# A change to a kernel

A Trainium2 kernel in Tile. Each change is traced through the code before it is run; then its result is given, and at the end why.

## The inputs

From the reference program:

~~~python
D_MODEL = 1024
BATCH = 1
SEQ = 512
DEPTH = 1
GRID_W = 64
CTX_LEN = 256
EPS = 1e-6
N_MOD = 6
HG_HEADS = 8
HG_DK = 128
HG_DV = 128
HG_WIDTH = HG_HEADS * HG_DK
HG_CHUNK = 32
CONV_WIDTH = D_MODEL
CONV_K = 3
N_HEADS = 16
N_KV_HEADS = 4
HEAD_DIM = 64
GQA_GROUP = N_HEADS // N_KV_HEADS
ATTN_WIDTH = N_HEADS * HEAD_DIM
KV_WIDTH = N_KV_HEADS * HEAD_DIM
Q_BLOCK = 128
ROPE_THETA = 10000.0
ATTN_SCALE = HEAD_DIM ** -0.5
N_BRANCHES = 3
IN_SPLITS = (HG_WIDTH,) * 5 + (CONV_WIDTH,) * 3 + (ATTN_WIDTH, KV_WIDTH, KV_WIDTH) + (D_MODEL,) * N_BRANCHES
IN_WIDTH = 5 * HG_WIDTH + 3 * CONV_WIDTH + ATTN_WIDTH + 2 * KV_WIDTH + N_BRANCHES * D_MODEL
N_EXPERTS = 16
EXPERT_FF = 1024
CAPACITY_FACTOR = 2
kernel_name = 'hybrid_diffusion_hgrn2_conv_gqa_ecmoe'
_drawn_inputs = setup_inputs
def setup_inputs(seed: int = 0) -> dict:
    key = jax.random.key(seed)
    ks = jax.random.split(key, 23)
    def nrm(k, shape, scale):
        return jax.random.normal(k, shape, jnp.float32) * scale
    return {
        'x': nrm(ks[0], (BATCH, SEQ, D_MODEL), 1.0),
        'c': nrm(ks[1], (BATCH, D_MODEL), 1.0),
        'ctx': nrm(ks[2], (BATCH, CTX_LEN, D_MODEL), 1.0),
        'c_ctx': nrm(ks[3], (D_MODEL,), 1.0),
        'ada_w': nrm(ks[4], (DEPTH, D_MODEL, N_MOD * D_MODEL), 0.5 * D_MODEL ** -0.5),
        'ada_b': nrm(ks[5], (DEPTH, N_MOD * D_MODEL), 0.02),
        'norm1_g': 1.0 + nrm(ks[6], (DEPTH, D_MODEL), 0.1),
        'norm2_g': 1.0 + nrm(ks[7], (DEPTH, D_MODEL), 0.1),
        'w_in': nrm(ks[8], (DEPTH, D_MODEL, IN_WIDTH), D_MODEL ** -0.5),
        'hg_lb_logits': nrm(ks[9], (DEPTH, 2, HG_WIDTH), 1.0),
        'hg_norm_g': 1.0 + nrm(ks[10], (DEPTH, HG_WIDTH), 0.1),
        'conv_w': nrm(ks[11], (DEPTH, CONV_K, CONV_WIDTH), CONV_K ** -0.5),
        'q_norm_g': 1.0 + nrm(ks[12], (DEPTH, HEAD_DIM), 0.1),
        'k_norm_g': 1.0 + nrm(ks[13], (DEPTH, HEAD_DIM), 0.1),
        'w_proj_a': nrm(ks[14], (DEPTH, HG_WIDTH, D_MODEL), HG_WIDTH ** -0.5),
        'w_proj_b': nrm(ks[15], (DEPTH, CONV_WIDTH, D_MODEL), CONV_WIDTH ** -0.5),
        'w_proj_c': nrm(ks[16], (DEPTH, ATTN_WIDTH, D_MODEL), ATTN_WIDTH ** -0.5),
        'w_out': nrm(ks[17], (DEPTH, D_MODEL, D_MODEL), D_MODEL ** -0.5),
        'router_w': nrm(ks[18], (DEPTH, D_MODEL, N_EXPERTS), D_MODEL ** -0.5),
        'w_gate': nrm(ks[19], (DEPTH, N_EXPERTS, D_MODEL, EXPERT_FF), D_MODEL ** -0.5),
        'w_up': nrm(ks[20], (DEPTH, N_EXPERTS, D_MODEL, EXPERT_FF), D_MODEL ** -0.5),
        'w_down': nrm(ks[21], (DEPTH, N_EXPERTS, EXPERT_FF, D_MODEL), EXPERT_FF ** -0.5),
        'final_norm_g': 1.0 + nrm(ks[22], (D_MODEL,), 0.1),
    }
def setup_inputs(seed=0):
    import zlib
    import numpy as np
    out = dict(_drawn_inputs(seed))
    spreads = {}
    factors = {'ctx': 7.296,
     'c_ctx': 3.165,
     'norm2_g': 3.078,
     'hg_norm_g': 4.908,
     'q_norm_g': 8.0,
     'k_norm_g': 8.0}
    for name, (base, spread) in spreads.items():
        noise = np.random.default_rng([zlib.crc32(name.encode()), seed]).standard_normal(out[name].shape)
        drawn = base * np.exp(spread * noise) if base else spread * noise
        out[name] = jnp.asarray(drawn.astype(out[name].dtype))
    for name, factor in factors.items():
        out[name] = (out[name] * factor).astype(out[name].dtype)
    return out
~~~

## The kernel

This version passes the check below. Parts that the changes do not touch are left out, as marked.

~~~python
from contextlib import ExitStack
import numpy as np
import concourse.bass as bass
import concourse.tile as tile
from concourse import mybir
F32 = mybir.dt.float32
F32R = mybir.dt.float32r
U8 = mybir.dt.uint8
AF = mybir.ActivationFunctionType
OP = mybir.AluOpType
AX = mybir.AxisListType
PSUM = bass.MemoryType.PSUM
D = 1024
S = 512
CT = 256
NT = CT + S
KC = D // 128
HEADS = 8
EPS = 1e-6
W_Q, W_ZF, W_ZB, W_I, W_G, W_P5, W_P6, W_P7 = (i * 1024 for i in range(8))
W_AQ = 8192
W_AK = 9216
W_AV = 9472
W_GATE = 9728
NE = 16
CAP = 64
RING = 20
LASTC = ((0, 256), (256, 256), (512, 256), (768, 128), (896, 128))
WARM = (0, 0, 2, 2, 2, 1, 1, 1)
WEND = 2
LATE = 2
ORDER = ("r6 r7 r8 r9 r10 r11 r12 r13 r19 a0 r0 r1 r2 r4 r18 r3 r5 r14 r15 r16 r17 b2 b0 b1").split()
MANUAL = {mybir.EngineType.SP, mybir.EngineType.PE}
NRAW = 2
AFTER = 2
LAG = 3
STEP = (7.0, 4.3)
AHEAD = 300
PTS = 6
def body(tc, x, ctx, cvec, ada_w, ada_b, ada_b0, n1g, n2g, hgn, convw, qg, kg, fng, w_in, w_pa, w_pb, w_pc, w_out,
# ... lines 41 to 43 left out
    def opn(name, side="left", space=None, bufs=1, **kw):
        e = ExitStack()
        if space is None:
            p = e.enter_context(tc.tile_pool(name=name, bufs=bufs, side=side, **kw))
        else:
            p = e.enter_context(tc.tile_pool(name=name, bufs=bufs, space=space, **kw))
        es.push(lambda *a, e=e: e.close())
        return p, e
    const, const_e = opn("const")
    ident = const.tile([128, 128], F32, name="ident")
    identr = const.tile([128, 128], F32R, name="identr")
    eps = const.tile([128, 1], F32, name="eps")
    idle = const.tile([128, 1], F32, name="idle")
    ones = const.tile([128, 128], F32, name="ones")
    gfc = const.tile([128, KC], F32, name="gfc")
    sc0 = const.tile([128, KC], F32, name="sc0")
    iota = const.tile([128, 68], F32, name="iota")
    vecs = const.tile([128, 8, 8], F32, name="vecs")
    ab = const.tile([128, 2, 2, 8], F32, name="ab")
    ab2 = const.tile([128, 2, 8], F32, name="ab2")
    adab = const.tile([128, 2, 8], F32, name="adab")
    sel = const.tile([128, NE], F32, name="sel")
    rt = const.tile([128, KC, NE], F32, name="rt")
    sso = const.tile([128, HEADS, 4], F32, name="sso")
    ps, ps_e = opn("ps", space=PSUM, bufs=2)
    def preload(sums):
        act.activation(idle, sums, AF.Sqrt)
    def split(hi, lo, src):
        act.activation(hi, src, AF.Copy)
        dve.tensor_sub(lo, src, hi)
# ... lines 74 to 85 left out
    ws, ws_e = opn("ws", bufs=2)
    oTp, oT_e = opn("oTp")
    oK = oTp.tile([128, 4, D], F32, name="oK")
    hlp, hl_e = opn("hlp")
    hH = hlp.tile([128, KC, S], F32R, name="hH")
    hL = hlp.tile([128, KC, S], F32R, name="hL")
    hcp, hc_e = opn("hcp")
    cH = hcp.tile([128, KC, CT], F32R, name="cH")
    cL = hcp.tile([128, KC, CT], F32R, name="cL")
    st, st_e = opn("st", side="right")
    cs = st.tile([128, KC, 2], F32, name="cs")
    sp.dma_start(cs, cvec)
    sc = st.tile([128, KC, 32], F32, name="sc")
    dve.memset(sc, 0.0)
    sg0 = st.tile([128, KC, 2], F32, name="sg0")
# ... lines 101 to 103 left out
    xin = st.tile([128, 6, D], F32, name="xin")
# ... lines 105 to 107 left out
    def wraw():
        return ws.tile([128, 2048], F32, name="raw", bufs=NRAW)
    ss = st.tile([128, 6], F32, name="ss")
    xnT = st.tile([128, KC, NT], F32, name="xnT")
    for t in range(6):
        junk = st.tile([128, D], F32, name="junk")
# ... lines 114 to 121 left out
    def adaw():
        turn[0] ^= 1
        return st.tile([128, 2048], F32, name="adaw", bufs=2) if turn[0] else wraw()
    def modulation(c):
# ... lines 126 to 129 left out
        p = ps.tile([128, 512], F32, name="d")
# ... lines 131 to 134 left out
        m = st.tile([128, 256], F32, name="mod", bufs=2)
# ... lines 136 to 142 left out
    def every2(v, k):
        o = k // 2 * 256 + k % 2
        return v[:, o:o + 255:2]
    def wblock(src, c0, n=256):
        raw = ws.tile([128, KC, n], F32, name="raw", bufs=NRAW)
        load = sp.dma_start(raw, src[:, c0:c0 + n].rearrange("(k p) n -> p k n", p=128))
        last_w.append(load)
        wh = ws.tile([128, KC, n], F32R, name="wh")
        wl = ws.tile([128, KC, n], F32R, name="wl")
        split(wh, wl, raw)
        return wh, wl
    def mm3_steps(p, lh, ll, rh, rl):
        for k in range(KC):
            pe.matmul(p, lh(k), rh(k), start=k == 0, stop=False)
            pe.matmul(p, lh(k), rl(k), start=False, stop=False)
            pe.matmul(p, ll(k), rh(k), start=False, stop=k == KC - 1)
            yield
    def mm3(*a):
        for _ in mm3_steps(*a):
            pass
    def cols(w, i):
        return (lambda k: w[0][:, k, i * 128:(i + 1) * 128]), (lambda k: w[1][:, k, i * 128:(i + 1) * 128])
    def lat_T(w, i, act_h=None, act_l=None):
        p = ps.tile([128, 512], F32, name="d")
        a, b = act_h if act_h is not None else hH, act_l if act_l is not None else hL
        mm3(p, *cols(w, i), lambda k: a[:, k], lambda k: b[:, k])
        return p
    def lat_T_steps(w, i):
        p = ps.tile([128, 512], F32, name="d")
        for _ in mm3_steps(p, *cols(w, i), lambda k: hH[:, k], lambda k: hL[:, k]):
            yield 2
        return p
    def ctx_T_steps(w, i):
        p = ps.tile([128, 512], F32, name="d")
        for _ in mm3_steps(p[:, :CT], *cols(w, i), lambda k: cH[:, k], lambda k: cL[:, k]):
            yield 1
        return p
    def tok(w, t, p):
        for _ in tok_steps(w, t, p):
            pass
    def tok_steps(w, t, p):
        h, l, o = (cH, cL, t * 128) if t < 2 else (hH, hL, (t - 2) * 128)
        return mm3_steps(p, lambda k: h[:, k, o:o + 128], lambda k: l[:, k, o:o + 128],
            lambda k: w[0][:, k], lambda k: w[1][:, k])
    pc, pc_e = opn("pc", space=PSUM, bufs=3)
    turns = 0
    for t0, n in ((0, 2), (2, 2), (4, 2)):
        for k in range(0, KC, 2):
            pt = pc.tile([128, 2, 2, 128], F32, name=("mi", "lv")[turns % 2])
# ... lines 192 to 200 left out
    pi = [pc.tile([128, 512], F32, name=n) for n in ("mi", "lv") for _ in range(3)]
    def first_block(k):
        for t in range(6):
            h_, l_, o = (cH, cL, t * 128) if t < 2 else (hH, hL, (t - 2) * 128)
            hs, ls = h_[:, k, o:o + 128], l_[:, k, o:o + 128]
            q = pi[t][:, :256]
            pe.matmul(q, hs, w[0][:, k], start=k == 0, stop=False)
            pe.matmul(q, hs, w[1][:, k], start=False, stop=False)
            pe.matmul(q, ls, w[0][:, k], start=False, stop=k == KC - 1)
    for k in range(KC):
# ... lines 211 to 213 left out
        for hi, lo, o, n, r in ((hH, hL, CT, S, 0), (cH, cL, 0, CT, 1)):
            hf = st.tile([128, S], F32, name="hf", bufs=4)
# ... lines 216 to 228 left out
    bT = bp.tile([128, KC, S], F32, name="bT")
    hg, hg_e = opn("hg", side="right", reuse_waits="tile")
    mkf = hg.tile([128, 8, 128], F32, name="mkf")
    sp.dma_start(mkf, masks_d)
    masks = hg.tile([128, 8, 128], U8, name="masks")
    pool.tensor_copy(masks, mkf)
    def hgrn_head(h, v, tt, kk, qq, qs):
        A = hg.tile([128, 4, 128], F32, name="A", bufs=2)
        ksum = hg.tile([128, S + 2], F32, name="kc", bufs=2)[:, 0:S]
        pool.tensor_add(ksum, kk[:, 0, CT:], kk[:, 1, CT:])
        p = pc.tile([128, 4, 128], F32, name="lv")
# ... lines 240 to 244 left out
        W = S
        qo = qq.offset
        for lv in range(7):
            m = 1 << lv
            def pairs(ap):
                return ap.rearrange("p (n two m) -> p n two m", two=2, m=m)
            kc = hg.tile([128, S + 2], F32, name="kc", bufs=2)[:, 0:S]
# ... lines 252 to 254 left out
            p = pc.tile([128, 4, 128], F32, name="lv")
# ... lines 256 to 276 left out
        for i0 in (0, 5):
            for j0, n in ((0, 4), (4, 1)):
                seg = order[i0 + j0:i0 + j0 + n]
                pk = pc.tile([128, 4, 128], F32, name="mi")
                for i, (d, c) in enumerate(seg):
                    pe.transpose(pk[:, i], kk[:, d, c * 128:(c + 1) * 128], ident)
                kt = hg.tile([128, 4, 128], F32, name="kt", bufs=1)
                act.activation(kt[:, :n], pk[:, :n], AF.Copy)
                pv = pc.tile([128, 4, 128], F32, name="mi")
                for i, (d, c) in enumerate(seg):
                    pe.matmul(pv[:, i], kt[:, i], v[:, c], start=True, stop=True)
                for i, (d, c) in enumerate(seg):
                    sn = hg.tile([128, 128], F32, name=f"S{d}", bufs=5)
# ... lines 290 to 298 left out
        po = pc.tile([128, 4, 128], F32, name="mi")
# ... lines 300 to 305 left out
        for c in range(4):
            jk = hg.tile([128, 128], F32, name="jk")
# ... lines 308 to 310 left out
    def pump(cost, every):
        due[0] += cost / every
        while due[0] >= 1.0 and chains:
            due[0] -= 1.0
            if next(chains[0], "end") == "end":
                chains.pop(0)
        due[0] = min(due[0], 1.0)
    def dense_head(h):
        r, i = divmod(h, 2)
        if i == 0:
            vs = [hg.tile([128, 6, 128], F32, name="v", bufs=3) for _ in range(2)]
            values_of[h], values_of[h + 1] = vs
            if r:
                w = wblock(w_in, W_I + r * 256)
                for t in range(0, 6, 2):
                    p = ps.tile([128, 2, 256], F32, name="d")
# ... lines 327 to 335 left out
        tt = hg.tile([128, 2, NT], F32, name="tt", bufs=3)
        kk = hg.tile([128, 2, NT], F32, name="kk", bufs=3)
        qq = hg.tile([128, 2, S], F32, name="qq", bufs=3)
# ... lines 339 to 348 left out
        qs = hg.tile([128, S], F32, name="qs", bufs=1)
# ... lines 350 to 357 left out
    def conv6(i, w):
        for c in range(2):
            p = yield from lat_T_steps(w, c)
            act.activation(bT[:, 2 * i + c], p, AF.Copy)
    def conv7(i, w, tmp, tag, bufs):
        for c in range(2):
            k = 2 * i + c
            p = yield from lat_T_steps(w, c)
            u = tmp.tile([128, S + 2], F32, name=tag, bufs=bufs)
            pool.memset(u[:, 0:1], 0.0)
            pool.memset(u[:, S + 1:S + 2], 0.0)
            dve.tensor_mul(u[:, 1:S + 1], p, bT[:, k])
            dve.tensor_scalar(bT[:, k], u[:, 0:S], vecs[:, 3, k:k + 1], None, op0=OP.mult)
            for j in (1, 2):
                dve.scalar_tensor_tensor(bT[:, k], u[:, j:j + S], vecs[:, 3 + j, k:k + 1], bT[:, k],
                                         op0=OP.mult, op1=OP.add)
    def conv5(i, w):
        for c in range(2):
            p = yield from lat_T_steps(w, c)
            dve.tensor_mul(bT[:, 2 * i + c], p, bT[:, 2 * i + c])
    def conv_items(i, tmp, tag, bufs):
        return [(W_P6 + i * 256, lambda w: conv6(i, w)), (W_P7 + i * 256, lambda w: conv7(i, w, tmp, tag, bufs)),
                (W_P5 + i * 256, lambda w: conv5(i, w))]
    class Filler:
        def __init__(self, items):
            self.items, self.cur, self.credit = list(items), None, 0.0
            self.w = wblock(w_in, self.items[0][0])
        def fill(self, amount):
            self.credit += amount
            while self.credit > 0 and (self.cur or self.items):
                if self.cur is None:
                    c0, fn = self.items.pop(0)
                    if c0 is None:
                        self.cur = fn()
                    else:
                        w = self.w
                        rest = [c for c, _ in self.items if c is not None]
                        self.w = wblock(w_in, rest[0]) if rest else None
                        self.cur = fn(w)
                try:
                    self.credit -= next(self.cur)
                except StopIteration:
                    self.cur = None
        def total(self):
            return sum(33 if c0 is not None else 3 for c0, _ in self.items)
        def drain(self):
            self.fill(1e9)
    early = Filler(conv_items(0, hg, "kc", 2) + conv_items(1, hg, "kc", 2))
    while chains:
        early.fill(1)
        pump(1, STEP[1])
    act.activation(sso, sso, AF.Sqrt, scale=1.0 / 128, bias=eps)
    dve.reciprocal(sso, sso)
    early.drain()
    hg_e.close()
    pc_e.close()
    cb, cb_e = opn("cb", side="right", reuse_waits="tile")
    cT = cb.tile([128, KC, S], F32, name="cT")
    kv, kv_e = opn("kv", side="right", reuse_waits="tile")
    kn = kv.tile([128, 6, 4, 64], F32, name="kn")
    va = kv.tile([128, 6, 256], F32, name="va")
    ropeq = kv.tile([128, 4, 4, 32], F32, name="ropeq")
    kt_, kt_e = opn("ktmp", side="right", reuse_waits="tile")
    cst = kt_.tile([128, 2, 4, 32], F32, name="cst")
    gq = kt_.tile([128, 64], F32, name="gq")
    gk = kt_.tile([128, 64], F32, name="gk")
    ropek = kt_.tile([128, 4, 4, 32], F32, name="ropek")
    act.dma_start(cst[:, 0], cos_d)
    act.dma_start(cst[:, 1], sin_d)
    act.dma_start(gq, bass.AP(tensor=qg.tensor, offset=qg.offset, ap=[[0, 128], [1, 64]]))
    act.dma_start(gk, bass.AP(tensor=kg.tensor, offset=kg.offset, ap=[[0, 128], [1, 64]]))
    dve.tensor_scalar(gq, gq, 0.125, None, op0=OP.mult)
    for tab, g in ((ropeq, gq), (ropek, gk)):
        for i, (cs_i, par) in enumerate(((0, 0), (1, 1), (1, 0), (0, 1))):
            dve.tensor_mul(tab[:, i], cst[:, cs_i], g[:, None, par::2].to_broadcast([128, 4, 32]))
    w = wblock(w_in, W_AK)
    kf = kt_.tile([128, 6, 4, 64], F32, name="kf")
    ssk = kt_.tile([128, 6, 4], F32, name="ssk")
    for t in range(0, 6, 2):
        p = ps.tile([128, 2, 256], F32, name="d")
        tok(w, t, p[:, 0])
        tok(w, t + 1, p[:, 1])
        act.activation(kf[:, t:t + 2].rearrange("p t h d -> p t (h d)"), p, AF.Copy)
        sq = kt_.tile([128, 2, 4, 64], F32, name="sq", bufs=2)
        act.activation(sq.rearrange("p t h d -> p t (h d)"), p, AF.Square)
        dve.tensor_reduce(ssk[:, t:t + 2], sq, axis=AX.X, op=OP.add)
    act.activation(ssk, ssk, AF.Sqrt, scale=1.0 / 64, bias=eps)
    dve.reciprocal(ssk, ssk)
    def rope(out_v, in_v, tab, nt, tmp, nh=4):
        shape = [128, nt, nh, 32]
        x1, x2 = in_v[:, :, :, 0::2], in_v[:, :, :, 1::2]
        tb = [tab[:, i][:, :, None, :].to_broadcast(shape) for i in range(4)]
        ta = [tmp.tile(shape, F32, name=f"rope{i}") for i in range(4)]
        dve.tensor_mul(ta[0], x1, tb[0])
        pool.tensor_mul(ta[1], x2, tb[1])
        dve.tensor_sub(out_v[:, :, :, 0:32], ta[0], ta[1])
        dve.tensor_mul(ta[2], x1, tb[2])
        pool.tensor_mul(ta[3], x2, tb[3])
        dve.tensor_add(out_v[:, :, :, 32:64], ta[2], ta[3])
    dve.tensor_mul(kf, kf, ssk[:, :, :, None].to_broadcast([128, 6, 4, 64]))
    for par in range(2):
        dve.tensor_mul(kn[:, 0:2, :, par * 32:par * 32 + 32], kf[:, 0:2, :, par::2],
                       gk[:, None, None, par::2].to_broadcast([128, 2, 4, 32]))
    rope(kn[:, 2:6], kf[:, 2:6], ropek, 4, kt_)
    w = wblock(w_in, W_AV)
    for t in range(0, 6, 2):
        p = ps.tile([128, 2, 256], F32, name="d")
        tok(w, t, p[:, 0])
        tok(w, t + 1, p[:, 1])
        act.activation(va[:, t:t + 2], p, AF.Copy)
    kt_e.close()
    hc_e.close()
    at, at_e = opn("at", side="right", reuse_waits="tile")
    psc, psc_e = opn("psc", space=PSUM, bufs=2)
    ksts, qsts, dens = {}, {}, {}
    def queries(g, w):
        kst = at.tile([128, 2, NT], F32R, name="kst", bufs=2)
        ksps = []
        for t0 in (0, 3):
            ksp = at.tile([128, 3, 2, 128], F32R, name="spl", bufs=2)
            src = kn[:, t0:t0 + 3, g, :]
            for r in range(2):
                act.activation(ksp[:, :, 0, r * 64:r * 64 + 64], src, AF.Copy)
                dve.tensor_sub(ksp[:, :, 1, r * 64:r * 64 + 64], src, ksp[:, :, 0, 0:64])
            ksps.append(ksp)
        qsps[g], qfs = [], []
        ssq = at.tile([128, 2, 2, 4], F32, name="ssq", bufs=2)
        def turn_keys(i):
            hl, j = divmod(i, 2)
            tp = psc.tile([128, 4, 128], F32R, name="tp")
            for t in range(3):
                pe.transpose(tp[:, t], ksps[j][:, t, hl], identr)
            act.activation(kst[:, hl, j * 384:j * 384 + 384], tp[:, 0:3].rearrange("p t c -> p (t c)").bitcast(F32),
                           AF.Copy)
        aside.extend([lambda i=i: turn_keys(i) for i in range(4)])
        for half in range(2):
            p = ps.tile([128, 2, 256], F32, name="d")
            for i in range(2):
                for _ in tok_steps(w, 2 + 2 * half + i, p[:, i]):
                    yield 1
            qf = at.tile([128, 2, 4, 64], F32, name="qf", bufs=2)
            qfs.append(qf)
            act.activation(qf.rearrange("p t h d -> p t (h d)"), p, AF.Copy)
            sq = at.tile([128, 2, 4, 64], F32, name="qsq")
            act.activation(sq.rearrange("p t h d -> p t (h d)"), p, AF.Square)
            dve.tensor_reduce(ssq[:, half], sq, axis=AX.X, op=OP.add)
        act.activation(ssq, ssq, AF.Sqrt, scale=1.0 / 64, bias=eps)
        dve.reciprocal(ssq, ssq)
        for half, qf in enumerate(qfs):
            dve.tensor_mul(qf, qf, ssq[:, half, :, :, None].to_broadcast([128, 2, 4, 64]))
            qo = at.tile([128, 2, 4, 64], F32, name="qsq")
            rope(qo, qf, ropeq[:, :, 2 * half:2 * half + 2], 2, at)
            qsp = at.tile([128, 2, 4, 128], F32R, name="spl", bufs=2)
            split(qsp[:, :, :, 0:64], qsp[:, :, :, 64:128], qo)
            qsps[g].append(qsp)
        ksts[g] = kst
    def turn_queries(g):
        qst = at.tile([128, 4, S], F32R, name="qst", bufs=2)
        def turn(half, hp):
            p = psc.tile([128, 4, 128], F32R, name="tp")
            for h2 in range(2):
                for t in range(2):
                    pe.transpose(p[:, 2 * h2 + t], qsps[g][half][:, t, 2 * hp + h2], identr)
            act.activation(qst[:, 2 * hp:2 * hp + 2, half * 256:half * 256 + 256],
                           p.rearrange("p (h t) c -> p h (t c)", t=2).bitcast(F32), AF.Copy)
            if half and hp:
                qsts[g] = qst
        aside.extend([lambda i=i: turn(i // 2, i % 2) for i in range(4)])
        return iter(())
    qsps, aside = {}, []
    units = [(g, hp, qt, hh) for g in range(4) for hp in range(2) for qt in range(4) for hh in range(2)]
    ev, pv, owed = {}, {}, []
    def scores(u):
        g, hp, qt, hh = units[u]
        if qt == 0 and hh == 0:
            dens[g, hp] = at.tile([128, 4, 2], F32, name="den", bufs=2)
        p = psc.tile([128, 2, 512], F32, name="sc")
        ql = qsts[g][:, 2 * hp + hh, qt * 128:qt * 128 + 128]
        for b, n in ((0, 512), (1, 256)):
            pe.matmul(p[:, b, :n], ql, ksts[g][:, 0, b * 512:b * 512 + n], start=True, stop=False)
            pe.matmul(p[:, b, :n], ql, ksts[g][:, 1, b * 512:b * 512 + n], start=False, stop=True)
        pf = p.rearrange("p a b -> p (a b)")[:, :NT]
        mx = at.tile([128, 1], F32, name="mx", bufs=4)
        dve.tensor_reduce(mx, pf, axis=AX.X, op=OP.max, negate=True)
        e = at.tile([128, NT], F32, name="e", bufs=2)
        act.activation(e, pf, AF.Exp, bias=mx, accum_out=dens[g, hp][:, qt, hh:hh + 1])
        ev[u] = e
    def turn_probs(u):
        e = ev.pop(u)
        pt = at.tile([128, 6, 128], F32, name="pt", bufs=PTS)
        for t0, n in ((0, 4), (4, 2)):
            tp = psc.tile([128, 4, 128], F32, name="tp")
            for t in range(n):
                pe.transpose(tp[:, t], e[:, (t0 + t) * 128:(t0 + t + 1) * 128], ident)
            if t0:
                dve.tensor_copy(pt[:, t0:t0 + n], tp[:, :n])
            else:
                act.activation(pt[:, t0:t0 + n], tp[:, :n], AF.Copy)
        pv[u] = pt
    def values(u):
        g, hp, qt, _ = units[u]
        av = psc.tile([128, 2, 128], F32, name="tp")
        for i, last in enumerate((u - 2, u)):
            pts = [pv.pop(last - 1), pv.pop(last)]
            for t in range(6):
                for hh in range(2):
                    pe.matmul(av[hh * 64:hh * 64 + 64, i], va[:, t, g * 64:g * 64 + 64], pts[hh][:, t],
                              start=t == 0, stop=t == 5)
        dve.tensor_copy(cT[:, 2 * g + hp, (qt - 1) * 128:(qt + 1) * 128], av.rearrange("p a b -> p (a b)"))
        if qt == 3:
            den = dens[g, hp]
            dve.reciprocal(den, den)
            rx = at.tile([128, 4, 2, 64], F32, name="rx")
            dve.tensor_copy(rx, den[:, :, :, None].to_broadcast([128, 4, 2, 64]))
            def divide():
                tp = psc.tile([128, 4, 128], F32, name="tp")
                for q in range(4):
                    pe.transpose(tp[:, q], rx[:, q].rearrange("p a b -> p (a b)"), ident)
                dve.tensor_mul(cT[:, 2 * g + hp], cT[:, 2 * g + hp], tp.rearrange("p a b -> p (a b)"))
            owed.append(divide)
    def q_items(g):
        return (W_AQ + g * 256, lambda w: queries(g, w)), (None, lambda: turn_queries(g))
    parts = []
    def early_part(c, w):
        it = c[1](w)
        parts.append(it)
        for _ in range(KC):
            yield next(it)
    def later_part():
        yield from parts.pop()
    c2, c3 = conv_items(2, at, "u", 1), conv_items(3, at, "u", 1)
    mm0, turn0 = q_items(0)
    first = Filler([mm0, c2[0], turn0])
    first.fill(33)
    for _ in range(4):
        first.fill(4)
        aside.pop(0)()
    first.drain()
    for _ in range(4):
        aside.pop(0)()
    fill_items = []
    for g, c in ((1, c2[1]), (2, c2[2]), (3, c3[0])):
        mm, turn = q_items(g)
        fill_items += [mm, (c[0], lambda w, c=c: early_part(c, w)), turn, (None, later_part)]
    fl = Filler(fill_items + c3[1:])
    def core(fn, u):
        with tc.high_priority(offset=AHEAD):
            fn(u)
    with tc.manual_schedule(engines=MANUAL):
        core(scores, 0)
        core(scores, 1)
        share = fl.total() / len(units)
        for u in range(len(units)):
            core(turn_probs, u)
            if u + 2 < len(units):
                while units[u + 2][0] not in qsts:
                    if aside:
                        aside.pop(0)()
                    fl.fill(1)
                core(scores, u + 2)
            fl.fill(share / 2)
            if owed:
                owed.pop()()
            elif aside:
                aside.pop(0)()
                fl.fill(1)
            if u % 4 == 0 and u:
                core(values, u - 1)
            fl.fill(share / 2)
        core(values, len(units) - 1)
        fl.fill(3)
        owed.pop()()
        fl.drain()
    at_e.close()
    kv_e.close()
    psc_e.close()
    pl, pl_e = opn("pl", space=PSUM, bufs=2)
    acp, ac_e = opn("acp", side="right", reuse_waits="tile")
    todo = [(g, k) for g in (1, 2) for k in range(KC)]
    accs = {}
    def by2(v):
        return v.rearrange("p (m q a) -> p m a q", q=128, a=2)
    def column(src, put, by=lambda v: v.rearrange("p (k q) -> p k q", q=128)):
        col = sgp.tile([128, KC], F32, name="col", bufs=2)
        for h in range(2):
            p = ps.tile([128, 512], F32, name="d")
            pe.matmul(p, ones, src[:, h * 512:(h + 1) * 512], start=True, stop=True)
            dg = sgp.tile([128, S], F32, name="sg").rearrange("p (k q) -> p k q", q=128)
            v = by(p)
            if len(v.shape) == 4:
                dve.tensor_mul(dg.rearrange("p (m a) q -> p m a q", a=2), v,
                               ident[:, None, None, :].to_broadcast([128, 2, 2, 128]))
            else:
                dve.tensor_mul(dg, v, ident[:, None, :].to_broadcast([128, 4, 128]))
            dve.tensor_reduce(col[:, 4 * h:4 * h + 4], dg, axis=AX.X, op=OP.add)
        put(col)
    def ada_more():
        if not todo:
            return
        g, k = todo.pop(0)
        w = wraw()
        sp.dma_start(w, ada_w[k * 128:(k + 1) * 128, g * 2048:(g + 1) * 2048])
        if k == 0:
            accs[g] = acp.tile([128, 2048], F32, name="acc")
            ab_r = acp.tile([1, 2048], F32, name="abr")
            act.dma_start(ab_r, ada_b[:, g].rearrange("o j n -> o (j n)"))
            dve.tensor_scalar(accs[g], w, sc0[:, k:k + 1], None, op0=OP.mult)
            dve.tensor_add(accs[g][0:1], accs[g][0:1], ab_r)
        else:
            dve.scalar_tensor_tensor(accs[g], w, sc0[:, k:k + 1], accs[g], op0=OP.mult, op1=OP.add)
        if k == KC - 1:
            lo, hi = accs[g][:, 0:1024], accs[g][:, 1024:2048]
            if g == 1:
                later.append(lambda: gate_rows(lo))
                later.append(lambda: column(hi, lambda p: dve.tensor_copy(ab2[:, 1], p), by2))
            else:
                later.append(lambda: column(lo, lambda p: dve.scalar_tensor_tensor(ab2[:, 0], p, 1.0, vecs[:, 1],
                                                                                  op0=OP.add, op1=OP.mult), by2))
                later.append(lambda: column(hi, lambda p: dve.tensor_copy(gfc, p)))
    def gate_rows(src):
        for h in range(2):
            p = ps.tile([128, 512], F32, name="d")
            pe.matmul(p, ones, src[:, h * 512:(h + 1) * 512], start=True, stop=True)
            act.activation(gb_a[:, h * 512:(h + 1) * 512], p, AF.Copy)
    later = []
    yp, y_e = opn("yp", reuse_waits="tile")
    y = yp.tile([128, KC, S], F32, name="y")
    brp, br_e = opn("brp", reuse_waits="tile", bufs=KC)
    sgp, sg_e = opn("sgp", reuse_waits="tile", bufs=2)
    gb_a = sgp.tile([128, D], F32, name="gb_a", bufs=1)
    def br_tiles(get):
        hs, ls = [], []
        for k in range(KC):
            h = brp.tile([128, S], F32R, name="brh")
            l = brp.tile([128, S], F32R, name="brl")
            split(h, l, get(k))
            hs.append(h)
            ls.append(l)
        return hs, ls
    def branch(b, w_p, get):
        hs = ls = None
        for j2 in range(4):
            wg = wblock(w_in, W_GATE + b * 1024 + j2 * 256)
            sgs = []
            for i in range(2):
                p = lat_T(wg, i)
                sg = sgp.tile([128, S], F32, name="sg")
                act.activation(sg, p, AF.Sigmoid)
                sgs.append(sg)
            if hs is None:
                hs, ls = br_tiles(get)
            wp = wblock(w_p, j2 * 256)
            ada_more()
            ada_more()
            for i in range(2):
                j = 2 * j2 + i
                p = ps.tile([128, 512], F32, name="d")
                mm3(p, *cols(wp, i), lambda k: hs[k], lambda k: ls[k])
                if b == 2:
                    dve.tensor_mul(y[:, j], p, sgs[i])
                else:
                    dve.tensor_mul(sgs[i], p, sgs[i])
                    pool.tensor_add(y[:, j], y[:, j], sgs[i])
            while later:
                later.pop(0)()
    branch(2, w_pc, lambda k: cT[:, k])
    branch(1, w_pb, lambda k: bT[:, k])
    ac_e.close()
    cb_e.close()
    b_e.close()
    xp, xp_e = opn("xp", side="right", reuse_waits="tile")
    x1 = xp.tile([128, 4, D], F32, name="x1")
    gsp, gs_e = opn("gsp", side="right", reuse_waits="tile")
    gs = gsp.tile([128, HEADS, S], F32, name="gs")
    for j2 in range(4):
        w = wblock(w_in, W_G + j2 * 256)
        for i in range(2):
            h = 2 * j2 + i
            p = lat_T(w, i)
            sg = sgp.tile([128, S], F32, name="sg")
            act.activation(sg, p, AF.Sigmoid)
            dve.tensor_mul(gs[:, h], sg, p)
    def a_lat(h):
        v = oK[:, :, h * 128:(h + 1) * 128]
        dve.tensor_mul(v, v, sso[:, h, :, None].to_broadcast([128, 4, 128]))
        p = pl.tile([128, 4, 128], F32, name="tp")
        for c in range(4):
            pe.transpose(p[:, c], v[:, c], ident)
        dve.scalar_tensor_tensor(gs[:, h], p.rearrange("p a b -> p (a b)"), vecs[:, 2, h:h + 1], gs[:, h],
                                 op0=OP.mult, op1=OP.mult)
        return gs[:, h]
    branch(0, w_pa, a_lat)
    pl_e.close()
    gs_e.close()
    wo, wo_e = opn("wo", side="right", reuse_waits="tile")
    def spread(col, dst, tmp):
        for h in range(2):
            p = ps.tile([128, 4, 128], F32, name="d")
            dg = tmp.tile([128, 4, 128], F32, name="oh", bufs=2)
            dve.tensor_mul(dg, ident[:, None, :].to_broadcast([128, 4, 128]),
                           col[:, 4 * h:4 * h + 4, None].to_broadcast([128, 4, 128]))
            for c in range(4):
                pe.matmul(p[:, c], ones, dg[:, c], start=True, stop=True)
            act.activation(dst[:, h * 512:(h + 1) * 512], p.rearrange("p a b -> p (a b)"), AF.Copy)
    ysplit = br_tiles(lambda k: y[:, k])
    ssp = wo.tile([128, 4, 4], F32, name="ssp")
    ss2 = xp.tile([128, 4], F32, name="ss2")
    facts = xp.tile([128, 4, NE + 2], F32, name="aff")
    aff = facts[:, :, :NE]
    dram, dram_e = opn("xd", space=bass.MemoryType.DRAM)
    xd = dram.tile([S, D], F32, name="xd")
    ra = wo.tile([128, KC, 32], F32, name="ra")
    dve.memset(ra, 0.0)
    dve.tensor_mul(ra[:, :, :NE], rt, ab2[:, 0, :, None].to_broadcast([128, KC, NE]))
    rk = wo.tile([128, NE, KC], F32, name="rk")
    dve.tensor_mul(rk, rt.rearrange("p k e -> p e k"), ab2[:, 1, None, :].to_broadcast([128, NE, KC]))
    rs = wo.tile([128, NE], F32, name="rs")
    dve.tensor_reduce(rs, rk, axis=AX.X, op=OP.add)
    rb = wo.tile([128, NE], F32, name="rb")
    pb = ps.tile([128, 512], F32, name="d")
    pe.matmul(pb[:, :NE], ones, rs, start=True, stop=True)
    dve.tensor_copy(rb, pb[:, :NE])
    pr_, pr_e = opn("pr", space=PSUM, bufs=1)
    lg = [pr_.tile([128, 2, 128], F32, name=f"lg{t}") for t in range(2)]
    pend = []
    def partial_logits(j2, t):
        tp = pr_.tile([128, 2, 2, 128], F32, name="tp", bufs=2)
        for kk in range(2):
            for i in range(2):
                pe.transpose(tp[:, kk, i], every2(x1[:, t + i], 2 * j2 + kk), ident)
        xT = wo.tile([128, 2, 2, 128], F32, name="xT", bufs=3)
        act.activation(xT, tp, AF.Copy)
        for kk in range(2):
            k = 2 * j2 + kk
            o = 32 * (k % 4)
            pe.matmul(lg[t // 2][o:o + 32], ra[:, k], xT[:, kk], start=k < 4, stop=k >= 4)
    for j2 in range(4):
        w = wblock(w_out, j2 * 256)
        cs_ = slice(j2 * 256, j2 * 256 + 256)
        xr = wo.tile([128, 4, 256], F32, name="xr", bufs=2)
        act.dma_start(xr, x[:, cs_].rearrange("(t p) n -> p t n", p=128))
        for t in range(0, 4, 2):
            p = ps.tile([128, 2, 256], F32, name="d")
            for i in range(2):
                o = (t + i) * 128
                mm3(p[:, i], lambda k: ysplit[0][k][:, o:o + 128], lambda k: ysplit[1][k][:, o:o + 128],
                    lambda k: w[0][:, k], lambda k: w[1][:, k])
            xt = wo.tile([128, 2, 256], F32, name="xt", bufs=2)
            dve.tensor_mul(xt, p, gb_a[:, None, cs_].to_broadcast([128, 2, 256]))
            dve.tensor_add(x1[:, t:t + 2, cs_], xt, xr[:, t:t + 2])
            if pend:
                partial_logits(*pend.pop())
            pend.append((j2, t))
            for i in range(2):
                jk = wo.tile([128, 256], F32, name="jk", bufs=2)
                act.activation(jk, x1[:, t + i, cs_], AF.Square, accum_out=ssp[:, t + i, j2:j2 + 1])
            if (j2, t) == (3, 0):
                preload(ssp[:, 0, 3:4])
    partial_logits(*pend.pop())
    for t in range(4):
        sp.dma_start(xd[t * 128:(t + 1) * 128], x1[:, t])
# ... lines 819 to 823 left out
    pl4 = pr_.tile([128, 4, NE], F32, name="tp", bufs=2)
    for t in range(2):
        lgs = wo.tile([128, 2, 128], F32, name="lgs", bufs=2)
# ... lines 827 to 839 left out
    slots = {f"r{i}": opn(f"r{i}", reuse_waits="tile")[0] for i in range(RING)}
    sm, sm_e = opn("sm", side="right", reuse_waits="tile")
    ma, ma_e = opn("ma", side="right", reuse_waits="tile")
    wsel = sm.tile([128, NE // 2], F32, name="wsel")
    norm = sm.tile([128, NE // 2], F32, name="norm")
    slot = sm.tile([128, 4, NE], F32, name="slot")
    mx = sm.tile([128, 4], F32, name="rmx")
    once = {"a": [], "b": []}
    for n, side in (("a0", "left"), ("b0", "right"), ("b1", "right"), ("b2", "right")):
        slots[n], e = opn(n, side=side, reuse_waits="tile")
# ... lines 850 to 866 left out
    def more(n):
        for src in wsrc[len(loaded):len(loaded) + n]:
            i = len(loaded)
            name = ORDER[i] if i < len(ORDER) else ring[(i - len(ORDER)) % RING]
            t = slots[name].tile(list(src.shape), F32, name="mw")
            sp.dma_start(t, src)
            if len(src.shape) == 2:
                t = t.rearrange("p (a f) -> p a f", a=2)
            loaded.append(t)
    def nxt():
        i = used[0]
        used[0] += 1
        free[0] += i >= len(ORDER) or ORDER[i][0] == "r"
        return loaded[i]
    def refill():
        more(free[0])
        free[0] = 0
# ... lines 884 to 891 left out
    pa = ps.tile([128, S], F32, name="d")
    for t in range(4):
        pe.transpose(pa[:NE, t * 128:(t + 1) * 128], aff[:, t], ident)
    rows = ma.tile([128, KC, 2 * CAP], F32, name="xT").rearrange("p k c -> p (k c)")
    wk, msk = rows[:NE, :S], rows[:NE, S:]
    dve.tensor_copy(wk, pa[:NE])
    one16 = ma.tile([128, 4, 2 * CAP], F32, name="ohs").rearrange("p t c -> p (t c)")[:NE]
    pool.memset(one16, 1.0)
    warm = ps.tile([128, S], F32, name="d")
    tops = [sm.tile([128, 8], F32, name=f"m8{i}") for i in range(CAP // 8)]
    for m8 in tops:
        pool.memset(m8, 0.0)
    def keep_warm(n, src):
        for _ in range(n):
            pe.matmul(warm[:8], src, x1[:, 0, :S], start=True, stop=True)
# ... lines 907 to 912 left out
    pos = ma.tile([128, 4, 2 * CAP], F32, name="oh", bufs=2).rearrange("p t c -> p (t c)")[:NE]
    dve.tensor_tensor_scan(pos, one16, msk, 0.0, OP.mult, OP.add)
    chosen = sm.tile([128, 4, NE], F32, name="chosen")
    p = ps.tile([128, 2, 4, NE], F32, name="d")
# ... lines 917 to 926 left out
    def one_hot(pr):
        e0 = 2 * pr
        ohf = ma.tile([128, 4, 2 * CAP], F32, name="oh", bufs=2)
        oh = ohf.bitcast(F32R)
        shape = [128, 4, 2, CAP]
        dve.tensor_tensor(oh.rearrange("p t (e c) -> p t e c", e=2), slot[:, :, e0:e0 + 2, None].to_broadcast(shape),
                          iota[:, None, None, 0:64].to_broadcast(shape), op=OP.is_equal)
        hot[pr] = oh, ohf
    def scaled(pr):
        ohs = ma.tile([128, 4, 2 * CAP], F32, name="ohs")
        dve.tensor_mul(ohs, hot[pr][1], ss2[:, :, None].to_broadcast([128, 4, 2 * CAP]))
        xs[pr] = ma.tile([128, KC, 2 * CAP], F32, name="xT"), ohs
    def evict(xT, p, k, on_act):
        if on_act:
            act.activation(xT[:, k], p, AF.Identity, scale=ab2[:, 0, k:k + 1], bias=ab2[:, 1, k:k + 1])
        else:
            dve.tensor_scalar(xT[:, k], p, ab2[:, 0, k:k + 1], ab2[:, 1, k:k + 1], op0=OP.mult, op1=OP.add)
    def pick(pr, k0, p, on_act):
        xT, ohs = xs[pr]
        n = p.shape[1]
        for i in range(n):
            for t in range(4):
                pe.matmul(p[:, i], every2(x1[:, t], k0 + i), ohs[:, t], start=t == 0, stop=t == 3)
        for i in range(n):
            evict(xT, p[:, i], k0 + i, on_act)
    def fetch(pr):
        xg = mb.tile([128, D], F32, name="hid")
        pool.indirect_dma_start(xg, None, xd, bass.IndirectOffsetOnAxis(ap=which.pop(pr), axis=0))
        dve.tensor_scalar(xg, xg, norm[:, pr:pr + 1], None, op0=OP.mult)
        fetched[pr] = xg
    def turn_rows(pr):
        xg = fetched.pop(pr)
        p = pm.tile([128, 2, 4, 128], F32, name="py")
        xT = ma.tile([128, KC, 2 * CAP], F32, name="xT")
        for k in range(KC):
            pe.transpose(p[:, k // 4, k % 4], every2(xg, k), ident)
        for k in range(4):
            evict(xT, p[:, 0, k], k, False)
            evict(xT, p[:, 1, k], k + 4, True)
        xs[pr] = xT, None
    def weights(pr):
        e0 = 2 * pr
        ohf = hot[pr][1]
        pw = ps.tile([128, NE + 2], F32, name="d")
        for t in range(4):
            pe.matmul(pw, ohf[:, t], facts[:, t], start=t == 0, stop=t == 3)
        if pr > 1:
            which[pr] = sm.tile([128, 1], mybir.dt.uint32, name="which", bufs=2)
# ... lines 975 to 979 left out
    def by_slot(pr):
        oT_t = mc.tile([128, S], F32R, name="ohT", bufs=2)
        tp = ps.tile([128, 4, 128], F32R, name="d")
        oh = hot.pop(pr)[0]
        for t in range(4):
            pe.transpose(tp[:, t], oh[:, t], identr)
        act.activation(oT_t, tp.rearrange("p a b -> p (a b)").bitcast(F32), AF.Copy)
        return oT_t
# ... lines 988 to 1000 left out
    def pair_chunks(kk, dst, src):
        wt = nxt(), nxt()
        for k2 in range(2):
            k = 2 * kk + k2
            for hf_ in range(2):
                for e in range(2):
                    pe.matmul(dst[64 * e:64 * e + 64, hf_], src[:, k, 64 * e:64 * e + 64],
                              wt[e][:, k2, hf_ * 512:hf_ * 512 + 512], start=k == 0, stop=k == KC - 1)
        refill()
    def early(k0):
        pick(0, k0, ps.tile([128, 2, 128], F32, name="d"), False)
# ... lines 1012 to 1016 left out
    waiting = None
    for pr in range(NE // 2):
        last = pr == NE // 2 - 1
        pg = pm.tile([128, 2, 512], F32, name="pg")
        pu = pm.tile([128, 2, 512], F32, name="pu")
        for kk in range(4):
# ... lines 1023 to 1031 left out
            if last and kk == 0:
                scatter(*waiting, 1, lambda t: ps.tile([128, 1, 512], F32, name="d"))
            if last and kk == LATE:
                n = len(loaded) - len(ORDER)
                vt, jk = [slots[ring[(n + i) % RING]].tile([128, 2, D], F32, name="mw") for i in range(2)]
# ... lines 1037 to 1048 left out
        hid = mb.tile([128, D], F32, name="hid")
        act.activation(hid, pg.rearrange("p a b -> p (a b)"), AF.Silu)
        dve.tensor_mul(hid, hid, pu.rearrange("p a b -> p (a b)"))
        if pr == 0:
            scaled(1)
            pn = pm.tile([128, 2, 4, 128], F32, name="py")
# ... lines 1055 to 1060 left out
        hT = mb.tile([128, KC, 128], F32, name="hT")
        for h4 in range(2):
            tp = ps.tile([128, 4, 128], F32, name="d")
# ... lines 1064 to 1067 left out
        if not last and waiting:
            scatter(*waiting, 2, lambda t: pm.tile([128, 2, 512], F32, name=("pg", "pu")[t // 2]))
# ... lines 1070 to 1072 left out
        py = pm.tile([128, 2, 512], F32, name="py")
# ... lines 1074 to 1077 left out
        if pr == 0:
# ... lines 1079 to 1081 left out
            acc = mc.tile([128, 4, D], F32, name="moe")
# ... lines 1083 to 1086 left out
        yt = mb.tile([128, D], F32, name="hid")
        yH = mb.tile([128, D], F32R, name="hT")
        yL = [mc.tile([128, 512], F32R, name="yL", bufs=2) for _ in range(2)]
        for hf_ in range(2):
            sl = slice(hf_ * 512, hf_ * 512 + 512)
            dve.tensor_scalar(yt[:, sl], py[:, hf_], wsel[:, pr:pr + 1], None, op0=OP.mult)
            split(yH[:, sl], yL[hf_], yt[:, sl])
        waiting = pr, turned.pop(pr), yH, yL
        if 0 < pr < NE // 2 - 2:
            fetch(pr + 2)
    oT_t = turned.pop(pr)
    sfp = sm.tile([128, 4, len(LASTC)], F32, name="sfp")
    sf = sm.tile([128, 4], F32, name="sf")
    yt = mb.tile([128, D], F32, name="hid")
    yH, yL = [mc.tile([128, 512], F32R, name="yL", bufs=2) for _ in range(2)]
    banks = (py[:, 0], pg[:, 0], pu[:, 0], py[:, 1], pg[:, 1])
    def column_block(cb):
        c0, n = LASTC[cb]
        sl = slice(c0, c0 + n)
        zl = slice(256 * (cb % 2), 256 * (cb % 2) + n)
        wt = (nxt(), nxt())
        for k in range(KC):
            for e in range(2):
                pe.matmul(banks[cb][64 * e:64 * e + 64, :n], hT[:, k, 64 * e:64 * e + 64], wt[e][:, k],
                          start=k == 0, stop=k == KC - 1)
        dve.scalar_tensor_tensor(yt[:, sl], banks[cb][:, :n], wsel[:, pr:pr + 1], gb_f[:, sl], op0=OP.mult, op1=OP.mult)
        split(yH[:, zl], yL[:, zl], yt[:, sl])
    def add_block(cb):
# ... lines 1115 to 1117 left out
        for t in range(0, 4, 2):
            p = ps.tile([128, 2, 256], F32, name="d")[:, :, :n]
# ... lines 1120 to 1144 left out
def layout(inp):
    f = {k: np.ascontiguousarray(np.asarray(v)) for k, v in inp.items()}
    def pp(v):
        return v.reshape(8, 128).T
# ... lines 1149 to 1182 left out
    a["iota_d"] = np.concatenate([np.tile(np.arange(1, 65), (128, 1)), np.arange(512).reshape(4, 128).T],
                                 axis=1).astype(np.float32)
    return {k: np.ascontiguousarray(v) for k, v in a.items()}
_ORDER = ["x", "ctx", "cvec", "ada_w", "ada_b", "ada_b0", "n1g", "n2g", "hgn", "convw", "qg", "kg", "fng", "w_in", "w_pa",
          "w_pb", "w_pc", "w_out", "router", "w_gate", "w_up", "w_down", "ident_d", "masks_d", "cos_d", "sin_d",
          "iota_d"]
def kernel(**inputs):
# ... lines 1190 to 1194 left out
    for n in _ORDER:
        arrays[f"in_{n}_dram"] = lay[n]
        args[n] = nc.dram_tensor(f"in_{n}_dram", lay[n].shape, mybir.dt.from_np(lay[n].dtype),
                                 kind="ExternalInput").ap()
    args["out"] = nc.dram_tensor("out_0_dram", (1, S, D), F32, kind="ExternalOutput").ap()
# ... lines 1200 to 1205 left out
~~~

## The check

Each version is built for the chip and then run in the instruction-level simulator with its race detector on. The run must end, and the outputs must be finite and agree with the reference within bounds. A version can fail by a data race, a semaphore race, a deadlock, NaN or inf, wrong values, a read of memory that it has not written, or a refusal by the build. The simulator fills memory that was never written with NaN and refuses most reads of bytes that still belong to an earlier tile. Tile gives a tile its slot at its first write; tiles of one tag take their slots in the order in which the code first writes them, while other ready work may be reordered; a deadlock over slots is found when the kernel is built. The race detector takes semaphore waits and drains, with what follows from them, as order. Queue order serves between TensorE's matmuls and transposes, except in the row-tile case below; on another engine it does not order a compute instruction's write after an earlier compute instruction's read, whatever the distance. It also counts as data races, when nothing orders them, two engines on one PSUM bank and 32-partition quadrant, reads included; two matmuls from different row tiles of one tiling mode into one bank and quadrant; and two Pool instructions in which different Q7 cores both read or both write the same 16 partitions, the cores being counted from each operand's start partition. A wait on an engine's compute instruction covers its earlier compute instructions. Most reads of SBUF or PSUM bytes last written under another tensor's name are refused, padding included.

## Change 1, to the kernel above

~~~diff
--- before.py
+++ after.py
@@ -593,8 +593,6 @@
         first.fill(4)
         aside.pop(0)()
     first.drain()
-    for _ in range(4):
-        aside.pop(0)()
     fill_items = []
     for g, c in ((1, c2[1]), (2, c2[2]), (3, c3[0])):
         mm, turn = q_items(g)
@@ -604,8 +602,14 @@
         with tc.high_priority(offset=AHEAD):
             fn(u)
     with tc.manual_schedule(engines=MANUAL):
+        while aside:
+            fl.fill(4)
+            aside.pop(0)()
+        fl.fill(2)
         core(scores, 0)
+        fl.fill(4)
         core(scores, 1)
+        fl.fill(5)
         share = fl.total() / len(units)
         for u in range(len(units)):
             core(turn_probs, u)
~~~

### Trace

1. The diff, hunk by hunk.
- Hunk 1 removes the four `aside.pop(0)()` after `first.drain()`. These are group 0's `turn` closures, touching tags `spl` (bufs=2), `qst` (bufs=2) and PSUM `tp`.
- Hunk 2 pops them inside `manual_schedule`, each after `fl.fill(4)`, and adds fills of 2, 4 and 5 around `scores` 0 and 1. The fills run `queries(1)` and then the start of `early_part(c2[1])`, and touch `aside`, `spl`, `kst`, `d`, `qf`, `qsq`, `ssq`, `raw`, `wh`/`wl` and `share`, among others.

2. State at `first.drain()`. The four earlier pops took group 0's `turn_keys`. `turn0` then ran `turn_queries(0)`, so `aside` = [T0, T1, T2, T3], with `turn(i // 2, i % 2)`. The `spl` tiles so far are ksp0 and ksp1 (readers written) and qsp0 and qsp1. Both slots are held by the qsp tiles. qsp0 is read by T0 and T1, qsp1 by T2 and T3.

3. The new loop by hand.
- Trip 1: `fl.fill(4)` pops `mm` of g=1. `queries(1)` runs its head: it writes ksp0' and ksp1' under `spl` and does `aside.extend` with K0..K3. It then makes 4 yields (token block 2, k=0..3). T0 is popped.
- Trips 2 to 4: 4 yields each, then T1, T2, T3. After 16 yields half 0's matmuls are written.
- Trips 5 to 8: yields 17 to 32, popping K0..K3. `aside` is then empty.
The loop makes 8 trips rather than 4, because `while aside` also takes the keys.

4. Does ksp0', written in the code before T0..T3, close a cycle over `spl`? ksp0' needs qsp0 released (T0 and T1 transposes on PE), and ksp1' needs qsp1 released (T2, T3). The ksp writes are `act.activation` and `dve.tensor_sub`. `MANUAL` holds only SP and PE, so ACT and DVE work that waits for a slot can be passed by ready work.
PE order is mm×4, T0, mm×4, T1, mm×4, T2, mm×4, T3, and so on. Each of these must avoid depending on ksp':
- The matmuls read `hH`/`hL` and `w` and write a `d` tile.
- The T transposes read qsp and write `tp` (bufs=2). T2 needs T0's `tp` released by the ACT copy into `qst`, a different tag from `spl`, and its inputs are ready.
- K0 is the first PE reader of ksp', and it comes after T3.
No cycle forms. This rests on ACT not being pinned, which `MANUAL` shows.

5. Weights. `Filler.__init__` writes w(q1) outside the block, and trip 1 writes w(c2[1]). `wh`/`wl` have bufs=2. The previous holders, w(q0) and w(c2[0]), have all readers written in `first`. So both new blocks get slots without waiting on later PE work.

6. After the loop. `fl.fill(2)` finishes `queries(1)`: half 1 is evicted, then the qsp' writes follow. qsp0' needs ksp0' released. `divmod(i, 2)` gives K0 and K2 for j=0 and K1 and K3 for j=1, and all four are already on PE. On StopIteration the credit is 2, so `early_part(c2[1])` starts and `wblock(q2)` is written. That block needs w(q1)'s slot, whose 32 trips are all written. One yield of 2 brings the credit to 0. `qf` (bufs=2), `qsq` (bufs=1) and `ssq` keep their internal order inside `queries`.

7. `scores(0)` reads `qsts[0]`, set by T3 (`if half and hp`), and `ksts[0]`. All four blocks of `qst` were written by trip 4, so nothing unwritten is read. `kst` for g=1 takes the second of two slots. `fill(4)` gives yields 2 and 3. `fill(5)` gives 3 yields and leaves credit at −1. Six of the 8 early yields are done, and one `d` tile stays open with no other `d` user between.

8. `share`. The remaining items are turn1 (3), later (3), two groups of 33+33+3+3, and `c3[1:]` 66. The total is 216, so share = 216/64 = 3.375. Group 1's turn comes at about u=1 and takes `qst` slot 2.
Can group 2 run too early? `kst(2)` needs `kst(0)` released by scores 15, which is written at u=13.
- mm2 starts after 4+16 credits, at about u=4, with extra `fill(1)` on each pop.
- Its head writes ksp'' under `spl`, which needs T(1) done. Those four pops occur around u=1..4, with K(2) popped after them.
- K(2) is then popped at about u=5..9, well before u=13.

9. K(2) needs its own check. K0(2) transposes into `tp`, and its ACT copy is the first write of `kst(2)`, which needs a third slot of a bufs=2 tag. `kst(0)` is read until scores 15 and `kst(1)` until scores 31. The copy therefore waits, holding one `tp` slot. K1(2), one unit later, holds the second `tp` slot. The next `turn_probs` transposes on PE need a `tp` slot and stand before scores 15 in the pinned PE order.

10. The count against the passing code. There share = 288/64 = 4.5, and mm2 starts after 32+16+16 = 64 credits less about 8 extra. That is u≈12 to 13, so K(2) lands at or after scores 15. In the changed code 44 credits are spent before the loop. The exact run from credit −1, at 1.6875 per half-fill:
- u0 ends the early yields at credit about −1.6.
- u1's second fill reaches turn1 and starts later_part.
- u2..u5 pop T(1) at 4.375 per unit, so later's 16 credits end near u5 and mm2's head runs.
- K0(2) is popped at u6 and K1(2) at u7.
At u8, `turn_probs` has no `tp` slot. One-slot progress holds only until K1(2).

11. Forecast. The cycle runs: PE `turn_probs(8)` waits for `tp`, `tp` waits for the `kst(2)` copy, the copy waits for the `kst(0)` release, and that release waits for scores 15, behind on PE. It follows from the pinned PE order on every schedule, and an error of a unit or two in step 10 does not reach u=13. No race or unwritten read was found earlier. The build should report a deadlock over slots.

Verdict before the run: it deadlocks (chance of passing: 4 in 100).

### Result

The version deadlocked.

~~~text
DeadlockException: Deadlock detected!
Tile u_6979 (needed by I-6980, InstMemset from kernel.py::367) is waiting for a slot of tag 'u' (without tag= or offset=, a tile's tag is its name) of pool 'at' (bufs=1); all of that tag's slots are held by u_6820.
Tile wh_5645 (needed by I-5647, InstActivation from kernel.py::72) is waiting for a slot of tag 'wh' (without tag= or offset=, a tile's tag is its name) of pool 'ws' (bufs=2); all of that tag's slots are held by wh_4985, wh_5245.
Tile kst_5249 (needed by I-5272, InstActivation from kernel.py::490) is waiting for a slot of tag 'kst' (without tag= or offset=, a tile's tag is its name) of pool 'at' (bufs=2); all of that tag's slots are held by kst_4548, kst_4787.
Tile raw_6348 (needed by I-6349, InstDMACopy from kernel.py::148) is waiting for a slot of tag 'raw' (without tag= or offset=, a tile's tag is its name) of pool 'ws' (bufs=2); all of that tag's slots are held by raw_5643, raw_5948.
Tile tp_5321 (needed by I-5322, InstMatmult from kernel.py::551) is waiting for a slot of tag 'tp' (without tag= or offset=, a tile's tag is its name) of pool 'psc' (bufs=2); all of that tag's slots are held by tp_5268, tp_5306.
If the tiles on a line above must be live at the same time, raise bufs= for their tag or give some of them another tag.
  line 1204, in kernel: with tile.TileContext(nc) as tc:
~~~

## Trying a fix

Steps 9 to 11 found it: kst_5249 is group 2's, kst_4548 and kst_4787 are groups 0 and 1, and tp_5268 and tp_5306 are the stranded key turns that block tp_5321. The pops must wait for scores 15, and for scores 31 in group 3.

~~~diff
--- before.py
+++ after.py
@@ -623,5 +623,5 @@
             if owed:
                 owed.pop()()
-            elif aside:
+            elif aside and u + 3 >= 16 * (len(qsps) - 2):
                 aside.pop(0)()
                 fl.fill(1)
~~~

The gate opens for group 2 at u=13 and group 3 at u=29, after `scores` 15 and 31. By count, group 1's turns end at u=4 before `queries(2)` starts, group 2's at u=21 before `queries(3)`, so neither is held back. Matmul fills continue meanwhile; their `qf` slots free because each group's keys turn before the next group. No tile grows. The main risk is another slot wait hidden behind this one, or an ordering fault in the new opening fills. Chance of passing: 84 in 100.

The patched version passed the check.

The pass confirms that holding `aside` back until scores 15 and 31 frees the cycle; the patched version was not run on a chip. The patch cures the fault and undoes no line of the change; it only moves the key turns of groups 2 and 3, each with its `fl.fill(1)`, to later units. "The pops must wait" is too strict: one may come earlier, as the passing kernel by count turns K0(3) at u=28. The pops inside `while units[u + 2][0] not in qsts` stay ungated, and by count are not reached.

## Why change 1 failed

Rule, from the code and the message: a slot frees only after its tile's readers, and pinned PE cannot pass a waiting instruction. Before the change only pacing protected these lines: no credit is spent before the loop and share = 282/64, about 4.41, so by recount the head of `queries(2)` runs at u=12 and its first key turn pops at u=14, after `scores(15)` is written at u=13.

On a chip. The build stops while the instructions are being ordered, so no program exists and nothing reaches a chip.

The trace in hindsight. Step 9 decided it; step 10's count is one unit late. After u0 the credit is -1.625, so u1's first fill (1.6875), not its second, reaches turn1; T(1) pops at u1 to u4, K0(2) at u5 and K1(2) at u6, and the blocked call is `turn_probs(7)`, not the `turn_probs(8)` of steps 10 and 11. Step 10's share for the passing code is also false: the total is 3×72+66 = 282, not 288. Neither error changes the cycle. The message bears out step 4's claim that ACT work waiting on `spl` can be passed: `spl` is absent from the waiting tags and the build reached group 2's `kst`. Step 4 relied on `pe`, `act` and `sp` being bound in left-out lines. The patched version passed with the opening fills unchanged, so the pops of the later keys, not those fills as such, closed the cycle.

To carry over. When a change alters how early filler work is issued under `manual_schedule`, by fills before a loop or by the share inside it, recount the trip at which each later tile of a bufs-limited tag is first written, and check it against the last reader of the slot it needs in the pinned PE order, including PSUM slots held while it waits.
